# A change to a kernel

A Trainium2 kernel in raw Bass. Each change is traced through the code before it is run; then its result is given, and at the end why.

## The inputs

From the reference program:

~~~python
D_MODEL = 1024
BATCH = 1
SEQ = 512
DEPTH = 1
N_META = 16
RWKV_HEAD_DIM = 64
RWKV_HEADS = D_MODEL // RWKV_HEAD_DIM
RWKV_WIDTH = RWKV_HEADS * RWKV_HEAD_DIM
DECAY_LORA = 64
AAA_LORA = 64
GATE_LORA = 160
RWKV_LN_EPS = 64e-5
DIFF_HEAD_DIM = 64
DIFF_HEADS = D_MODEL // (2 * DIFF_HEAD_DIM)
DIFF_V_DIM = 2 * DIFF_HEAD_DIM
DIFF_QK_WIDTH = 2 * DIFF_HEADS * DIFF_HEAD_DIM
DIFF_V_WIDTH = DIFF_HEADS * DIFF_V_DIM
ROPE_THETA = 500000.0
ROPE_DIM = DIFF_HEAD_DIM // 4
D_FF = 4 * D_MODEL
N_BRANCH = 2
Q_BLOCK = 128
NORM_EPS = 1e-5
SUBLN_EPS = 1e-5
RWKV_COLS = 3 * RWKV_WIDTH + DECAY_LORA + AAA_LORA + GATE_LORA
DIFF_COLS = 2 * DIFF_QK_WIDTH + DIFF_V_WIDTH
GATE_COLS = N_BRANCH * D_MODEL
N_IN = RWKV_COLS + DIFF_COLS + GATE_COLS
_first_inputs = first_inputs
_narrow_inputs = first_inputs
CHUNK = 64
GDN_HEADS = 4
GDN_DK = 128
GDN_DV = 128
CONV_W = 4
GLA_HEADS = 4
GLA_DK = 64
GLA_DV = 128
GLA_RANK = 16
GLA_NORMALIZER = 16.0
HGRN_HEADS = 4
HGRN_EXPAND = 128
def setup_inputs(seed=0):
    out = dict(first_inputs(seed))
    for name, value in second_inputs(seed + 1).items():
        if name != "x":
            out[name + "_2"] = value
    for name, value in third_inputs(seed + 2).items():
        if name != "x":
            out[name + "_3"] = value
    return out
def setup_inputs(seed=0):
    import zlib
    import numpy as np
    out = dict(_drawn_inputs(seed))
    spreads = {}
    factors = {'gdn_dt_bias_2': 5.397,
     'norm_gain_3': 8.0,
     'b_forget_3': 8.0,
     'fox_qk_gain_3': 8.0,
     'moba_qk_gain_3': 8.0,
     'swa_qk_gain_3': 8.0,
     'sinks_3': 64.0,
     'rel_bias_3': 8.0}
    for name, (base, spread) in spreads.items():
        noise = np.random.default_rng([zlib.crc32(name.encode()), seed]).standard_normal(out[name].shape)
        drawn = base * np.exp(spread * noise) if base else spread * noise
        out[name] = __import__('jax').numpy.asarray(drawn.astype(out[name].dtype))
    for name, factor in factors.items():
        out[name] = (out[name] * factor).astype(out[name].dtype)
    return out
~~~

## The kernel

This version passes the check below. Parts that the changes do not touch are left out, as marked.

~~~python
import math
import numpy as np
import concourse.bass as bass
from concourse import mybir
F32 = mybir.dt.float32
F32R = mybir.dt.float32r
ALU = mybir.AluOpType
ACT = mybir.ActivationFunctionType
AXX = mybir.AxisListType.X
MUL, ADD, SUB, MAX, MIN = ALU.mult, ALU.add, ALU.subtract, ALU.max, ALU.min
# ... lines 11 to 17 stand in the diff
LATE = ("u1", "u2", "u4", "u8", "u16", "u32", "u64", "l1", "pl1", "pu1", "pu2", "pu4", "pu8", "pu16", "pid",
        "rst128", "sel16", "oh")
def constants():
    i = np.arange(128)
# ... lines 22 to 29 left out
    for l in LEVELS:
        same = (i[:, None] // (2 * l)) == (i[None, :] // (2 * l))
        up = same & (i[:, None] % (2 * l) < l) & (i[None, :] % (2 * l) >= l)
        c[f"u{l}"] = up * 1.0
# ... lines 34 to 76 left out
    P = {}
    def vec(name, a):
        a = np.asarray(a, np.float32).reshape(-1)
        P[name] = a.reshape(-1, 128).T
# ... lines 81 to 84 left out
        P[name] = z
    def rep(name, a):
        P[name] = np.broadcast_to(np.asarray(a, np.float32).reshape(1, -1), (128, np.asarray(a).size))
# ... lines 88 to 128 left out
def pack_weights(I):
    A = lambda n: np.asarray(I[n], np.float32).reshape(np.asarray(I[n]).shape[-2:]) if np.asarray(I[n]).ndim == 3 else np.asarray(I[n], np.float32)
# ... lines 131 to 149 left out
    at = {}
# ... lines 151 to 153 left out
        at[n] = w[:, off:off + s]
# ... lines 155 to 171 left out
    wg, wu, wd = [np.asarray(I[n])[0] for n in ("w_gate_2", "w_up_2", "w_down_2")]
# ... lines 173 to 180 left out
    at, off = {}, 0
    for n, s in zip("fq fk fv ff fg mq mk mv mg sq sk sv sg wq wk wv wg".split(),
                    (256, 256, 256, 4, 256, 256, 256, 256, 256, 256, 256, 256, 256, 256, 128, 128, 256)):
        at[n] = w[:, off:off + s]
# ... lines 185 to 207 left out
def layout(inputs):
    I = {k: np.asarray(v) for k, v in inputs.items()}
    x = np.concatenate([I["meta_tokens"], I["x"][0]], 0)
    xT = x.T.reshape(8, 128, T1).transpose(1, 0, 2).reshape(128, 8 * T1)
# ... lines 212 to 217 left out
class Book:
# ... lines 219 to 224 left out
    def up(self, sem, event, by=1):
        self.count[sem] = self.count.get(sem, 0) + by
        self.now[event] = (sem, self.count[sem])
        return self.sem(sem), by
# ... lines 229 to 235 left out
class Engine:
    def __init__(self, nc, eng, book, step):
        self.nc, self.eng, self.book, self.step, self.seen, self.work = nc, eng, book, step, {}, []
# ... lines 239 to 243 left out
    def own(self, ins, event):
        sem = self.of(event)
        ins.then_inc(*self.book.up(sem, event))
# ... lines 247 to 272 left out
    def act(self, out, a, f, *event, bias=0.0, scale=1.0, accum=None):
        if f in (ACT.Exp, ACT.Ln) and not self.logs:
            self.eng.preload_act_table_set("natural_log_exp_and_others")
            self.logs = True
        elif f in (ACT.Sigmoid, ACT.Silu, ACT.Tanh, ACT.Sqrt):
            self.logs = False
        self.own(self.eng.activation(out, a, f, bias=bias, scale=scale, accum_out=accum), event)
# ... lines 280 to 282 left out
    def copy(self, out, a, *event, scale=1.0):
        self.own(self.eng.activation(out, a, ACT.Copy, scale=scale), event)
class Vector(Engine):
    def tt(self, out, a, b, op, *event):
        self.own(self.eng.tensor_tensor(out, a, b, op), event)
# ... lines 288 to 292 left out
    def stt(self, out, a, s, b, op0, op1, *event):
        self.own(self.eng.scalar_tensor_tensor(out=out, in0=a, scalar=s, in1=b, op0=op0, op1=op1), event)
# ... lines 295 to 301 left out
        self.own(self.eng.tensor_reduce(out, a, AXX, op, negate=neg), event)
# ... lines 303 to 306 left out
class Tensor(Engine):
    def __init__(self, nc, eng, book, ps, ring, ident):
        super().__init__(nc, eng, book, "pe")
        self.ps, self.ring, self.ident = ps, ring, ident
        self.free, self.nbank, self.kept, self.slabs = [None] * 8, 0, set(), []
    def bank(self, n, *emptied):
        while (n == 2 and self.nbank % 2) or any((self.nbank + i) % 8 in self.kept for i in range(n)):
            self.nbank += 1
        b = self.nbank % 8
        self.nbank += n
        for i in range(b, b + n):
            if self.free[i]:
                self.wait_ge(*self.book.at(*self.free[i]))
            self.free[i] = emptied
        self.book.put(("bank",) + emptied, b)
        return b
    def keep(self, b, n=1):
        self.kept |= set(range(b, b + n))
    def drop(self, b, n=1):
        self.kept -= set(range(b, b + n))
# ... lines 327 to 336 left out
    def did(self, *event):
        sem = self.of(event)
        self.last_ins.then_inc(*self.book.up(sem, event))
# ... lines 340 to 342 left out
    def colsum(self, event, emptied, ones, srcs, T, of=()):
# ... lines 344 to 351 left out
    def mm3(self, outs, wh, wl, xh, xl, first, last):
        hw = xh.shape[1] // len(outs)
        for i, (a, x) in enumerate(((wh, xh), (wh, xl), (wl, xh))):
            for j, o in enumerate(outs):
                self.mm(o, a, x[:, j * hw:(j + 1) * hw], first and i == 0, last and i == 2)
def view(ps, b, n, T, m0=0, m1=128):
# ... lines 358 to 360 left out
def h2(ap):
    return ap.rearrange("p (a t) -> p a t", a=2)
class Memory:
    def __init__(self, nc, arena, ring, at):
        self.nc, self.arena, self.top, self.at, self.made = nc, arena, 0, at, {}
# ... lines 366 to 385 left out
    def __init__(self, K, name, offs, hi, behind=None):
        self.name, self.offs, self.behind = name, offs, behind
        self.highs, self.lows, self.after, self.then = 0, 0, [], None
# ... lines 389 to 398 left out
    A = K.A
# ... lines 400 to 409 left out
    V = K.V
# ... lines 411 to 415 left out
HALF = SLAB // 2
def pe_half(K, run, off):
    P, i = K.P, len(run.offs)
# ... lines 419 to 424 left out
    G, i = K.G, run.lows
# ... lines 426 to 459 left out
    P = K.P
# ... lines 461 to 466 left out
    P, T, todo = K.P, xh[0].shape[1], []
    for wh, wl, emptied, m in (first, second):
# ... lines 469 to 471 left out
        for n, (wh, wl, out, m) in enumerate(todo):
# ... lines 473 to 476 left out
    P, T = K.P, src.shape[1]
    P.wait_ge(*K.book.at(*of))
    P.mm(K.ps[:, 512 * b:512 * b + T], K.c["ones"], src, k == 0, k == 7)
def pe_lin3(K, run, i, emptied, xh, xl, of=(), nk=8, x0=0):
    P, T = K.P, xh[0].shape[1]
    n = 2 if T > 512 else 1
    wh, wl = pe_weights(K, run, i)
    b = P.bank(n, *emptied)
    outs = [K.ps[:, 512 * (b + j):512 * (b + j) + T // n] for j in range(n)]
    for k in range(nk):
        if x0 + k < len(of):
            P.wait_ge(*K.book.at(*of[x0 + k]))
        P.mm3(outs, wh(k), wl(k), xh[x0 + k], xl[x0 + k], k == 0, k == nk - 1)
    P.did("slab", run.name, i)
def pe_lin(K, off, done, emptied, x, T, m=128, of=()):
    P = K.P
# ... lines 493 to 502 left out
def out_of(K, n, T, *emptied, m0=0, m1=128):
    return view(K.ps, K.book.get(("bank",) + emptied, 0), n, T, m0, m1)
def bank_of(K, *emptied):
    return K.book.get(("bank",) + emptied, 0)
def act_squares(K, name, x, sq, T, of=()):
    A = K.A
# ... lines 509 to 512 left out
def pe_sum8(K, name, sq, T, of=None):
# ... lines 514 to 516 left out
    A, n = K.A, 2 if T > 512 else 1
    A.wait_ge(*K.book.at("sum", name))
    A.inv_root(h2(rs) if n == 2 else rs, out_of(K, n, T, "root", name), "root", name, scale=scale, bias=eps)
def dve_rms(K, name, x, wcol, out, T, rs, o0=0):
    V = K.V
# ... lines 522 to 524 left out
def pe_lnorm(K, name, x, sq, T, of=()):
    P = K.P
    P.colsum(("mean", name), ("centred", name, 7), K.c["ones"], [x[:, k * T:(k + 1) * T] for k in range(8)], T, of)
    pe_sum8(K, name, sq, T)
def dve_centre(K, name, x, T):
    V, n = K.V, 1
    V.wait_ge(*K.book.at("mean", name))
    for k in range(8):
        xs = x[:, k * T:(k + 1) * T]
# ... lines 534 to 537 left out
def dve_lnorm_parts(K, name, x, g, b_, hi, lo, T, rs):
    V = K.V
    dve_centre(K, name, x, T)
    V.wait_ge(*K.book.at("root", name))
    for k in range(8):
        xs = x[:, k * T:(k + 1) * T]
# ... lines 544 to 546 left out
def dve_lnorm(K, name, x, g, b_, out, T, rs):
    V = K.V
    dve_centre(K, name, x, T)
    V.wait_ge(*K.book.at("root", name))
    for k in range(8):
        xs = x[:, k * T:(k + 1) * T]
# ... lines 553 to 556 left out
def memory1(K):
    M, T, m = K.mem, T1, Bag()
    m.base = M.top
    m.hh, m.h = M(8 * T), M(8 * T)
    m.hh_r, m.h_r = M.rounded(m.hh, T), M.rounded(m.h, T)
    m.wr = Run(K, "heads", [], [])
    m.mark = M.top
    m.hres, m.sq, m.rs = M(8 * T), M(8 * T), M(T)
    late, M.limit = M.limit, M.arena.shape[1]
    M.top = m.mark
# ... lines 567 to 572 left out
    m.at, m.bt = m.pads[0][:, 0:T], m.pads[1][:, 0:T]
# ... lines 574 to 578 left out
    m.fin = [M(T) for _ in range(2)]
# ... lines 580 to 582 left out
    m.df = d = Bag()
    d.q, d.k, d.t1, d.t2, d.V, d.O = M(T), M(T), M(T), M(T), M(5 * 128), M(T)
    d.P = [M(T) for _ in range(4)]
    d.aw = [M(512) for _ in range(2)]
    d.am, d.sc = M(256), M(64)
    unit = M.top
    m.toks = {n: M(NCH * 128) for n in ("V", "B", "Kh", "At")}
    m.unit = []
    for _ in range(2):
# ... lines 592 to 594 left out
        u.ATp, u.Xp, u.XTp, u.M0, u.M1, u.Yp = [M(32 * NCH) for _ in range(6)]
        u.lead = M.arena[:, M.top - 3 * 32 * NCH:M.top - 32 * NCH].rearrange("p (c t) -> p c t", t=64)
        m.unit.append(u)
    for u in m.unit:
# ... lines 599 to 606 stand in the diff
    m.oy_r, m.od_r, m.oyh_r, m.odh_r = [M.rounded(q, T) for q in (m.oy, m.od, m.oyh, m.odh)]
    m.mg_r, m.mgh_r = m.oy_r, m.oyh_r
    m.wg = Run(K, "gates", run_of(27 * SLAB, 8) + [(g * SLAB, SLAB) for g in (61, 64, 67)] + run_of(68 * SLAB, 23), wh, [("rw_yc", NCH - 1, 7)] * 3)
    M.top = m.mark + 8 * T
    m.rs2 = M(T)
    m.rl = [M(T) for _ in range(2)]
    m.Hh, m.Hl = M(16 * T), M(16 * T)
    m.Hh_r, m.Hl_r = M.rounded(m.Hh, T), M.rounded(m.Hl, T)
    up, down = run_of(91 * SLAB, 32), run_of(123 * SLAB, 32)
    wh = wh[1:3] + wh[0:1]
# ... lines 617 to 623 stand in the diff
    K.P.mm3([K.ps[0:wh.shape[1], 512 * (b + j):512 * (b + j) + 264] for j in range(2)], wh, wl, m.hh_r[k], m.h_r[k], k == 0, k == 7)
BLK = ((0, 32), (32, 32), (64, CH - 64))
EH = math.exp(-0.5)
def p3(ap):
    return ap[0:CH, 0:32 * NCH].rearrange("p (c t) -> p c t", c=NCH)
def u3(ap):
    return ap[0:CH, 0:T1].rearrange("p (c t) -> p c t", c=NCH)
def v3(ap):
    return ap.rearrange("p (c t) -> p c t", c=NCH)
def blk(K, b, ci, rows=slice(0, CH), w=CH):
    o = 512 * (b + ci // 3) + (ci % 3) * w
    return K.ps[rows, o:o + w]
def part(K, b, ci, k, n, w=32):
    return K.ps[k:k + n, 512 * b + w * ci:512 * b + w * ci + w]
def pe_rwkv(K, m):
    P, at, ps, p, c, T = K.P, K.book.at, K.ps, K.p, K.c, T1
    for i, rows in enumerate((128, 128, 32)):
        b = P.bank(2, "lora_sh", i)
        for half in range(2):
            wh, wl, done = pe_half(K, m.wr, i * SLAB + half * HALF)
# ... lines 644 to 648 left out
    def prep(hp):
        for i, nme in enumerate("rkv"):
            b = P.bank(2, "rw_sh", hp, i)
            P.keep(b, 2)
            for half in range(2):
                wh, wl, done = pe_half(K, m.wr, (3 + 3 * hp + i) * SLAB + half * HALF)
# ... lines 655 to 700 left out
    P.beside, P.pace = pe_diff(K, m), 0.7
# ... lines 702 to 704 left out
    for hp in range(8):
# ... lines 706 to 729 left out
        for nme, l, r in (("Ak", m.kt, m.at), ("Mb", m.bt, d.rt), ("Mk", m.kt, d.rt)):
            b2 = [P.bank(2, "rw_masked", nme, hp, hh) for hh in range(2)]
            for ci in range(NCH):
                S = slice(CH * ci, CH * ci + CH)
# ... lines 734 to 773 left out
        for hh in range(2):
# ... lines 775 to 778 left out
            for ci in range(NCH):
                I = slice(32 * ci, 32 * ci + 32)
                P.mm(part(K, bz, ci, 32, 32), u.XTp[B_, I], u.Yp[B_, I])
            P.did("rw_inv", "Z", 32, hp, hh)
            for ci in range(NCH):
                I = slice(32 * ci, 32 * ci + 32)
# ... lines 785 to 821 left out
        by = P.bank(2, "rw_y", hp)
        P.keep(by, 2)
        P.wait_ge(*at("rw_wt", hp))
        for ci in range(NCH):
            S = slice(CH * ci, CH * ci + CH)
# ... lines 827 to 835 left out
            if ci < NCH - 1:
                b = P.bank(1, "rw_s", ci + 1, hp)
                for hh in range(2):
                    u, R = m.unit[hh], slice(64 * hh, 64 * hh + 64)
                    C = slice(128 * ci + 64 * hh, 128 * ci + 64 * hh + 64)
# ... lines 841 to 846 left out
            for hh in range(2):
                u, R = m.unit[hh], slice(64 * hh, 64 * hh + 64)
                C = slice(128 * ci + 64 * hh, 128 * ci + 64 * hh + 64)
                heads.append((u, R, C, blk(K, by, ci, R)))
                P.wait_ge(*at("rw_masked", "Mk", hp, hh))
                P.wait_ge(*(at("rw_us", ci, hp, hh) if ci else at("rw_u0", hp, hh)))
            for u, R, C, o in heads:
                P.mm(o, m.toks["V"][0:CH, C], u.Mk[0:CH, S], True, False)
            for u, R, C, o in heads:
                P.mm(o, u.U0[0:CH, 64 * ci:64 * ci + 64], u.Mb[0:CH, S], False, ci == 0)
            for u, R, C, o in heads if ci else ():
                P.mm(o, so[R, :], d.rt[R, S], False, True)
            P.did("rw_yc", ci, hp)
            P.advance()
        P.drain()
        P.drop(by, 2)
        f = finish(hp)
# ... lines 864 to 879 stand in the diff
            gate(g, k)
    P.drain()
    for _ in P.beside:
        pass
    P.pace = 0.0
    P.stage_end("pe", "heads")
    for g in range(2):
        gate(g, 2)
def act_rwkv(K, m):
    A, at, ps, p, T = K.A, K.book.at, K.ps, K.p, T1
    for k in range(8):
        A.wait_ge(*at("normed", "mix", k))
        A.copy(m.hh_r[k][:], m.h[:, k * T:k * T + T], "h_hi", k)
    A.wait_ge(*at("shz"))
    for i, rows in enumerate((128, 128, 32)):
        A.wait_ge(*at("lora", i))
        A.copy(h2(m.sh[i][0:rows, 1:T + 1]), out_of(K, 2, T, "lora_sh", i, m1=rows), "lora_sh", i)
# ... lines 897 to 920 left out
        A.act(m.e, m.cum, ACT.Exp, scale=EH)
# ... lines 922 to 925 left out
    def finish(hp):
        y, s1 = m.fin
        A.wait_ge(*at("rw_yc", NCH - 1, hp))
        if hp:
            A.wait_ge(*at("oy_kept", hp - 1))
# ... lines 931 to 940 left out
    A.beside, A.pace = act_diff(K, m), 0.7
# ... lines 942 to 1013 left out
    A.pace = 0.0
# ... lines 1015 to 1017 left out
def dve_rwkv(K, m):
    V, at, ps, p, c, T = K.V, K.book.at, K.ps, K.p, K.c, T1
# ... lines 1020 to 1077 left out
    def finish(hp):
        d = m.sets[hp % 2]
        col = slice(hp, hp + 1)
        y, s1 = m.fin
# ... lines 1082 to 1095 left out
    V.beside, V.pace = dve_diff(K, m), 0.7
# ... lines 1097 to 1189 left out
    V.pace = 0.0
# ... lines 1191 to 1197 left out
def pe_diff(K, m):
    P, at, ps, c, T, d = K.P, K.book.at, K.ps, K.c, T1, m.df
    def lin(i, emptied):
        b = P.bank(2, *emptied)
        P.keep(b, 2)
        for half in range(2):
            wh, wl, done = pe_half(K, m.wr, (35 + i) * SLAB + half * HALF)
# ... lines 1205 to 1218 left out
        half = []
# ... lines 1220 to 1290 left out
    A, at, ps, c, T, d = K.A, K.book.at, K.ps, K.c, T1, m.df
# ... lines 1292 to 1351 left out
def dve_diff(K, m):
    V, at, ps, c, p, T, d, lam = K.V, K.book.at, K.ps, K.c, K.p, T1, m.df, m.lam
# ... lines 1354 to 1379 left out
    for hd in range(8):
        for i, nme in enumerate("qk"):
# ... lines 1382 to 1385 left out
            if hd and i == 0:
                V.wait_ge(*at("od_kept", hd - 1))
            V.tt(d.t1, x, c["cos"], MUL)
            yield
            V.wait_ge(*at("df_rot", nme, hd))
            V.tt(h2(d.t2), out_of(K, 2, T, "df_sin", nme, hd), h2(c["sin"]), MUL, "df_sin", nme, hd)
            V.tt(x, d.t1, d.t2, ADD, "df_roped", nme, hd)
# ... lines 1393 to 1402 left out
        V.stt(d.t1, d.O, lam[:, 5:6], d.t1, MUL, MUL, "df_od", hd)
        yield
def pool_heads(K, m, oy, od):
    G, at, T = K.G, K.book.at, T1
# ... lines 1407 to 1419 stand in the diff
    G.wait_ge(*at("end", "act", "heads"))
# ... lines 1421 to 1427 stand in the diff
def branch_slab(k):
    return 8 + k if k < 3 else 4 + 3 * k
def pe_gates(K, m):
    for k in range(8):
        pe_lin3(K, m.wg, k, ("orw", k), m.oyh_r, m.oy_r, [("oy_low" if third(j) else "oy_split", j) for j in range(8)])
# ... lines 1433 to 1455 stand in the diff
            A.wait_ge(*at("merged", k - 3))
            act_gate(K, m, g, k)
        act_next(K, m.wg, branch_slab(k))
    for k in range(8):
        act_next(K, m.wg, 26 + k)
        if k:
            act_widened(K, m, k - 1)
        if k > 5:
            act_hi(K, m.wm, k - 6)
# ... lines 1465 to 1476 stand in the diff
    for k in range(8):
        oy = m.oy[:, k * T:k * T + T]
        V.wait_ge(*at("oy_in", k // 4))
        if third(k):
            V.cp(m.oyh_r[k][:], oy, "oy_hi", k)
        else:
            split_dve(V, m.oyh_r[k][:], oy, m.oy_r[k][:], "oy_split", k)
    for k in range(8):
        dve_next(K, m.wg, k)
        for j in (2 * k - 8, 2 * k - 7) if k > 3 else ():
            V.wait_ge(*at("od_in"))
            V.cp(m.odh_r[j][:], m.od[:, j * T:j * T + T], "od_hi", j)
    for k in range(8):
        S = slice(k * T, k * T + T)
        s0, s1 = m.sg[2 * (k % 3)], m.sg[2 * (k % 3) + 1]
        for i in range(branch_slab(k) - (2 if k > 2 else 0), branch_slab(k) + 1):
            dve_next(K, m.wg, i)
        V.wait_ge(*at("gate", 0, k))
        V.wait_ge(*at("orw", k))
# ... lines 1496 to 1502 stand in the diff
    for k in range(8):
        xs = m.orw[:, k * T:k * T + T]
        dve_next(K, m.wg, 26 + k)
        if k:
            dve_widened(K, m, k - 1)
        if k == 7:
# ... lines 1509 to 1523 stand in the diff
            G.wait_ge(*at("oy_hi", k))
            G.tt(m.oy_r[k][:], m.oy[:, S], m.oyh_r[k][:], SUB, "oy_low", k)
    for k in range(8):
        G.wait_ge(*at("od_hi", k))
        G.tt(m.od_r[k][:], m.od[:, k * T:k * T + T], m.odh_r[k][:], SUB, "od_low", k)
    for k in range(8):
# ... lines 1530 to 1546 stand in the diff
                    kx = 8 * g + kk
                    P.wait_ge(*at("H_split", half, kx))
                    P.mm3(outs, wh(kk), wl(kk), m.Hh_r[kx], m.Hl_r[kx], kx == 0, kx == 15)
                P.did("slab", "mlp", i)
                i += 1
            if half:
                for kk in (k - 1,) if k < 7 else (6, 7):
                    if kk == 0:
                        bs, bm = P.bank(1, "floor"), P.bank(1, "centred", "ln0", 7)
                        P.keep(bs)
                        P.keep(bm)
                    if kk >= 0:
                        S = slice(kk * T2, kk * T2 + T2)
                        P.wait_ge(*at("xsq", kk))
                        P.mm(K.ps[:, 512 * bs:512 * bs + 512], K.c["ones"], m.sqx[:, S], kk == 0, kk == 7)
                        P.mm(K.ps[:, 512 * bm:512 * bm + 512], K.c["ones"], m.out[:, S], kk == 0, kk == 7)
    P.did("xsums")
    P.also("mean", "ln0")
# ... lines 1565 to 1571 stand in the diff
            S = slice(k * T, k * T + T)
            act_next(K, m.wm, i)
            if i == 1:
                act_root(K, "mlp", m.rs2, T, 1.0 / 1024, K.c["eps5"])
# ... lines 1576 to 1578 left out
        for k in range(8):
            for g in range(2):
                act_next(K, m.wm, i)
                if k == 0 and g == 0:
                    act_squared(K, m, half, 15)
                i += 1
            if half and k:
                act_finished(K, m, k - 1)
    act_finished(K, m, 7)
# ... lines 1588 to 1606 stand in the diff
            dve_next(K, m.wm, i)
            if i == 0:
                V.wait_ge(*at("root", "mlp"))
            if k:
                dve_hidden(K, m, half, k - 1)
# ... lines 1612 to 1618 stand in the diff
            for g in range(2):
                dve_next(K, m.wm, i)
                if k == 0 and g == 0:
# ... lines 1622 to 1631 stand in the diff
    pe_sum8(K, "mix", m.sq, T1)
    pe_rwkv(K, m)
    pe_gates(K, m)
    pe_mlp(K, m)
def act_block1(K, m):
    K.A.wait_ge(*K.book.at("x_in"))
    act_squares(K, "mix", m.hres, m.sq, T1)
    act_root(K, "mix", m.rs, T1, 1.0 / 1024, K.c["eps5"])
# ... lines 1640 to 1642 left out
def dve_block1(K, m):
    V, T = K.V, T1
    V.wait_ge(*K.book.at("root", "mix"))
    for k in range(9):
        if k < 8:
            S = slice(k * T, k * T + T)
            V.stt(m.h[:, S], m.hres[:, S], K.p["nmix"][:, k:k + 1], m.rs, MUL, MUL, "normed", "mix", k)
        if k:
            V.wait_ge(*K.book.at("h_hi", k - 1))
            V.tt(m.h_r[k - 1][:], m.h[:, (k - 1) * T:k * T], m.hh_r[k - 1][:], SUB, "h_low", k - 1)
# ... lines 1653 to 1660 left out
    M, T, m = K.mem, T2, Bag()
# ... lines 1662 to 1665 left out
    m.G = {n: M(16) for n in ("be", "nbe", "v", "sp", "g", "cu", "to", "ec", "el", "eks", "bec", "ea", "s", "s2")}
# ... lines 1667 to 1669 left out
    U.q, U.k, U.v, U.g, U.er, U.D, U.DT, U.A, U.AT, U.XT = [M(T) for _ in range(10)]
    U.M, U.VB, U.KB, U.KS, U.qi, U.u, U.wT, U.n0, U.n1 = [M(T) for _ in range(9)]
# ... lines 1672 to 1677 left out
    W.t0, W.t1, W.n0, W.n1, W.n2 = [M(T) for _ in range(5)]
    m.W = W
    m.V, m.Gt, m.acc = [M(T) for _ in range(2)], [M(T) for _ in range(2)], [M(T) for _ in range(2)]
    m.Sg, m.el = [M(128) for _ in range(2)], M(8)
    m.L = {n: M(4) for n in ("m", "e", "r", "lb", "om", "llb", "l1")}
    M.top = (M.top + 7) // 8 * 8
    m.spare, m.sg = M.top, m.rs
    m.hh = [M(T) for _ in range(6)] + [K.c["rst88"][:, 0:T], K.c["oh"]]
    m.hh_r = [M.rounded(q, T)[0] for q in m.hh]
    wh = [K.p[n] for n in ("w2a2", "g2a", "g2b")] + [K.c["cossin"][:, 0:1024]]
    m.wx = Run(K, "mixers", [], wh)
    w0 = N1 * SLAB
    M.top = mark
    m.Oh, m.bg = M(12 * T), M(24 * T)
    assert M.top <= m.spare
    m.h_r, m.O_r, m.Oh_r, m.y_r = [M.rounded(q, T) for q in (m.h, m.O, m.Oh, x)]
    m.wb = Run(K, "branches", [(w0 + 46 * SLAB + k * (SLAB + 512), 512) for k in range(24)] + run_of(w0 + 81 * SLAB, 8),
               wh)
    M.top = mark
    m.xh = m.O[:, 0:8 * T]
    m.xt, m.xs, m.hot, m.ysb = M(8 * T), M(16 * T), M(4 * T), [M(1024) for _ in range(2)]
# ... lines 1699 to 1704 left out
    wh = [M(1024), M(1024), m.O[:, 10 * T:12 * T]]
# ... lines 1706 to 1715 left out
    M.top = m.start
# ... lines 1717 to 1738 left out
def pe_mixers(K, m):
    P, at, ps, c, p, T, U, W = K.P, K.book.at, K.ps, K.c, K.p, T2, m.U, m.W
# ... lines 1741 to 1744 left out
    def glin(off, done, emptied):
        b = P.bank(1, *emptied)
        P.keep(b)
        for half in range(2):
            wh, wl, over = pe_half(K, m.wx, off + half * HALF)
            for k in range(4):
                kx = 4 * half + k
# ... lines 1752 to 1779 left out
    for half in range(2):
        wh, wl, over = pe_half(K, m.wx, w0 + half * HALF)
        qh, ql, q_over = pe_half(K, m.wx, w0 + SLAB + half * HALF)
        for k in range(4):
            kx = 4 * half + k
            P.wait_ge(*at("normed", "ln0", kx))
# ... lines 1786 to 1797 left out
        P.last_ins = P.eng.transpose(bk(b)[:, 24:32], m.LR[32:40, J4[3]], c["ident"][32:40, 32:40])
# ... lines 1799 to 2001 left out
    def gates():
        for i in range(24):
            b = P.bank(1, "b_gate", i)
            P.keep(b)
            for half in range(2):
                wh, wl, over = pe_half(K, m.wx, w0 + 45 * SLAB + i * (SLAB + 512) + half * HALF)
                for k in range(4):
                    kx = 4 * half + k
# ... lines 2010 to 2018 left out
def act_mixers(K, m, bg):
    A, at, ps, c, p, T, U, W, G = K.A, K.book.at, K.ps, K.c, K.p, T2, m.U, m.W, m.G
# ... lines 2021 to 2040 left out
    def gate_out():
        if made:
# ... lines 2043 to 2047 left out
            A.eng.dma_start(bg[:, i * T:i * T + T], m.sg).then_inc(*K.book.up("b_kept", ("b_kept", i), by=16))
# ... lines 2049 to 2173 left out
        A.act(x, x, ACT.Exp, scale=-1.0)
# ... lines 2175 to 2231 left out
    V, at, ps, c, p, T, U, W, G = K.V, K.book.at, K.ps, K.c, K.p, T2, m.U, m.W, m.G
# ... lines 2233 to 2480 left out
    G, at, W = K.G, K.book.at, m.W
# ... lines 2482 to 2521 left out
    A, at, T = K.A, K.book.at, T2
# ... lines 2523 to 2536 left out
    V, at, T = K.V, K.book.at, T2
# ... lines 2538 to 2575 left out
def pool_branches(K, m, bg):
    G, at, T = K.G, K.book.at, T2
# ... lines 2578 to 2581 left out
    for n in range(4):
        k0, k1 = GATE_PART.index(n), 8 - GATE_PART[::-1].index(n)
        S = slice(3 * k0 * T, 3 * k1 * T)
        G.eng.dma_start(m.bg[:, S], bg[:, S]).then_inc(*K.book.up("b_gates%d" % n, ("b_gates", n), by=16))
# ... lines 2586 to 2589 left out
def pe_experts(K, m):
    P, at, ps, c, T = K.P, K.book.at, K.ps, K.c, T2
# ... lines 2592 to 2615 left out
        for half in range(2):
# ... lines 2617 to 2645 left out
    def up(g, i, *emptied):
        wh, wl = pe_weights(K, m.we, i)
        b = P.bank(1, *emptied)
        for k in range(8):
            xs = m.xs_r[8 * (g % 2) + k]
            P.wait_ge(*at("e_xs", g, k))
            P.mm3([bk(b)[:, 0:256]], wh(k), wl(k), xs[:, 0:256], xs[:, 256:512], k == 0, k == 7)
        P.did("slab", "experts", i)
    def down(g):
# ... lines 2655 to 2657 left out
        for kk in range(8):
# ... lines 2659 to 2661 left out
            P.wait_ge(*at("e_H", g, kk))
            wh, wl = m.we.hi[i % 3], K.ring_r[n % RING]
            for n in range(4):
                S, C = slice(128 * (n // 2), 128 * (n // 2) + 128), slice(512 * (n % 2), 512 * (n % 2) + 512)
# ... lines 2666 to 2698 left out
def act_experts(K, m, yd):
    A, at, T = K.A, K.book.at, T2
# ... lines 2701 to 2707 left out
    for half in range(2):
# ... lines 2709 to 2718 left out
    for g in range(GROUPS):
# ... lines 2720 to 2734 left out
        for kk in range(8):
# ... lines 2736 to 2742 left out
        for s in range(2):
# ... lines 2744 to 2746 left out
            A.eng.dma_start(yd[r0:r0 + 128, :], m.ysb[s]).then_inc(*K.book.up("yst%d" % s, ("e_st", g, s), by=16))
# ... lines 2748 to 2755 left out
def dve_experts(K, m):
    V, at, T, R, p = K.V, K.book.at, T2, m.R, K.p
    dve_first(K, m.we)
    V.wait_ge(*at("root", "ln1"))
    for k in range(9):
        if k < 8:
            S = slice(k * T, k * T + T)
# ... lines 2763 to 2780 left out
    for g in range(GROUPS):
        for e in range(4):
# ... lines 2783 to 2790 left out
            for f in range(2):
                kx = 2 * e + f
                S = slice(256 * kx, 256 * kx + 256)
# ... lines 2794 to 2798 left out
            if g == GROUPS - 1:
                S = slice(1024 * e, 1024 * e + 1024)
# ... lines 2801 to 2807 left out
        for kk in range(8):
# ... lines 2809 to 2828 left out
    V, at, R, p = K.V, K.book.at, m.R, K.p
# ... lines 2830 to 2852 left out
    V, at, R, p = K.V, K.book.at, m.R, K.p
# ... lines 2854 to 2858 left out
        before, here, all_ = cu[:, 12 + 4 * j:16 + 4 * j], cu[:, 4 * j:4 * j + 4], cu[:, 16 + 4 * j:20 + 4 * j]
# ... lines 2860 to 2869 left out
    V, at, R, p = K.V, K.book.at, m.R, K.p
# ... lines 2871 to 2899 left out
def pool_experts(K, m, table, wall, slots, yd):
    G, at = K.G, K.book.at
    G.wait_ge(*at("end", "dve", "branches"))
    G.eng.dma_start(m.slot, slots).then_inc(*K.book.up("r_slots", ("r_slots",), by=16))
# ... lines 2904 to 2906 left out
    for n, (off, size, done) in enumerate(K.P.slabs):
        if off is None:
            slot = n % RING
            G.wait_ge(*at(*K.P.slabs[n - RING][2]))
            G.eng.indirect_dma_start(K.ring[:, slot * SLAB:slot * SLAB + SLAB], None, by_row,
                                     bass.IndirectOffsetOnAxis(ap=m.place[:, 4:5], axis=0),
                                     element_offset=(done[2] - 96) * SLAB).then_inc(*K.book.up("gslot%d" % slot, ("slot%d" % slot, n), by=16))
# ... lines 2914 to 2917 left out
        G.eng.indirect_dma_start(m.yt[j], None, yd, bass.IndirectOffsetOnAxis(ap=m.place[:, j:j + 1], axis=0)).then_inc(
            *K.book.up("got%d" % j, ("e_got", j), by=16))
# ... lines 2920 to 2927 left out
    A, at, T = K.A, K.book.at, T2
# ... lines 2929 to 2937 left out
def dve_block2(K, m):
    K.V.wait_ge(*K.book.at("con_late"))
    V, at, T = K.V, K.book.at, T2
    dve_centre(K, "ln0", m.x, T)
    V.wait_ge(*at("floor"))
# ... lines 2943 to 2945 left out
    for k in range(9):
        if k < 8:
            xs = m.x[:, k * T:k * T + T]
# ... lines 2949 to 2959 left out
KIND = ("fox", "fox", "moba", "moba", "stick", "stick", "swa", "swa")
def memory3(K, x):
    M, T, m = K.mem, T2, Bag()
# ... lines 2963 to 2972 left out
        d.q, d.k, d.V, d.g, d.s0, d.s1, d.P0, d.P1, d.t0, d.t1, d.t2, d.t3 = [M(T) for _ in range(12)]
# ... lines 2974 to 3021 left out
def pe_block3(K, m):
# ... lines 3023 to 3027 left out
    def glin(off, done, emptied):
        b = P.bank(1, *emptied)
        P.keep(b)
        for half in range(2):
            wh, wl, over = pe_half(K, m.wz, off + half * HALF)
            for k in range(4):
                kx = 4 * half + k
# ... lines 3035 to 3171 left out
    for half in range(2):
        fh, fl, f_over = pe_half(K, m.wz, w0 + half * HALF)
        qh, ql, q_over = pe_half(K, m.wz, w0 + SLAB + half * HALF)
        for k in range(4):
            kx = 4 * half + k
# ... lines 3177 to 3179 left out
            P.wait_ge(*at("fx_low", kx))
# ... lines 3181 to 3188 left out
    for k in range(8):
        b = P.bank(1, "out_sum", k)
        for half in range(2):
            wh, wl, over = pe_half(K, m.wz, w0 + (32 + k) * SLAB + half * HALF)
# ... lines 3193 to 3198 left out
def act_block3(K, m):
# ... lines 3200 to 3228 left out
    def softmax_pair(t):
        kind, d, hd = KIND[t], of_tile(m, t)[0], 2 * (t % 2)
# ... lines 3231 to 3307 left out
    for k in range(8):
        xs = m.x[:, k * T:k * T + T]
# ... lines 3310 to 3320 left out
def dve_block3(K, m):
# ... lines 3322 to 3326 left out
    def qk_tile(t, n, gain):
        d = of_tile(m, t)[0]
        x, s1 = (d.q, d.s1) if n == "q" else (d.k, d.P1)
# ... lines 3330 to 3350 left out
    def softmax_pair(t):
        kind, d, hd = KIND[t], of_tile(m, t)[0], 2 * (t % 2)
# ... lines 3353 to 3398 left out
    def sticks(t):
# ... lines 3400 to 3405 left out
        for r in range(2):
            for j in range(4):
                W = 512 - 128 * j
                s0, s1 = (d.s0, d.s1) if j % 2 == 0 else (d.P0, d.P1)
                s0, s1, z, lk = s0[:, 0:W], s1[:, 0:W], m.Zk[j][:, 0:W], m.Lk[j][:, 0:W]
# ... lines 3411 to 3463 left out
    for k in range(8):
        xs = m.x[:, k * T:k * T + T]
        V.wait_ge(*at("out_lin", k))
        V.tt(xs, xs, out_of(K, 1, T, "out_sum", k), ADD, "out_sum", k)
def pool_block3(K, m, skew):
# ... lines 3469 to 3471 left out
    for i in range(8):
        W, skewed = m.vec[i].shape[1], "skewed%d" % i
        G.wait_ge(*K.book.at("tb_v", i))
        eng.dma_start(skew[i][0:128 * W].rearrange("(p w) -> p w", w=W), m.vec[i]).then_inc(*K.book.up(skewed, (skewed, i), by=16))
    for i in range(8):
# ... lines 3477 to 3480 left out
        eng.dma_start(m.table[i][:, 0:n], line).then_inc(*K.book.up(table, (table, i), by=16))
    while m.wz.lows < len(m.wz.offs):
        pool_half(K, m.wz)
def layout_engines(nc, book, xT, out, con, par, wall, slots, at, blocks=(1, 2, 3)):
# ... lines 3485 to 3505 left out
    assert at["con"]["oh"][0] + 512 == at["ncon"] and at["con"]["sel16"][0] + 2560 == at["ncon"]
    o = at["con"]["cos"][0]
    K.c["cossin"] = cb[:, o:o + 2 * T1]
# ... lines 3509 to 3512 left out
    for i, (k, v) in enumerate(small):
        K.c[k] = eps[:, i:i + 1]
    m1 = memory1(K)
    m2 = memory2(K, m1.out)
# ... lines 3517 to 3524 stand in the diff
    with nc.Block() as block:
        @block.tensor
        def _(eng):
# ... lines 3528 to 3531 left out
            if 1 in blocks:
                pe_block1(K, m1)
# ... lines 3534 to 3538 left out
        def _(eng):
# ... lines 3540 to 3543 left out
            if 1 in blocks:
                act_block1(K, m1)
# ... lines 3546 to 3563 left out
        def _(eng):
            K.G = Vector(nc, eng, book, "pool")
            def late_constants():
                n = late - 512
                eng.dma_start(cl[:, 0:n], con[:, early:early + n]).then_inc(*book.up("con_late", ("con_late",), by=16))
            def table():
# ... lines 3570 to 3572 left out
                eng.dma_start(K.c["oh"], con[:, o:o + n]).then_inc(*book.up("con_oh", ("con_oh",), by=16))
            if 1 in blocks:
                pool_block1(K, m1, oy, od, late_constants)
# ... lines 3576 to 3580 left out
        def _(eng):
            sp = Engine(nc, eng, book, "sp")
            eng.dma_start(cb, con[:, 0:early]).then_inc(*book.up("con", ("con",), by=16))
            eng.dma_start(pb, par).then_inc(*book.up("par", ("par",), by=16))
            if 1 in blocks:
                eng.dma_start(m1.hres, xT).then_inc(*book.up("x_in", ("x_in",), by=16))
            else:
                eng.dma_start(m1.out, xT).then_inc(*book.up("x_in", ("x_in",), by=16))
            slabs = K.P.slabs
            for n, (off, size, done) in enumerate(slabs):
                if n >= RING and off is not None:
                    sp.wait_ge(*book.at(*slabs[n - RING][2]))
                if off is None:
                    continue
                slot = n % RING
# ... lines 3596 to 3602 stand in the diff
def program(nc, scratch, xT, out, con, par, wall, slots, at, blocks=(1, 2, 3)):
    first = Book(scratch[0], {})
    layout_engines(scratch[0], first, *scratch[1:], at, blocks)
    second = Book(nc, first.now)
    layout_engines(nc, second, xT, out, con, par, wall, slots, at, blocks)
    assert second.now == first.now
# ... lines 3609 to 3614 left out
def tensors(nc, arrays):
    d = [nc.dram_tensor(k, list(v.shape), F32, kind="ExternalInput").ap() for k, v in arrays.items()]
    out = nc.dram_tensor("out_0", [128, 8 * 512], F32, kind="ExternalOutput").ap()
    return [d[0], out, *d[1:]]
def kernel(**inputs):
    import concourse.bacc as bacc
    from concourse.bass_utils import run_bass_kernel_spmd as run
    xT, con, par, w = layout(inputs)
# ... lines 3623 to 3639 left out
~~~

## The check

Each version is built for the chip and then run in the instruction-level simulator with its race detector on. The run must end, and the outputs must be finite and agree with the reference within bounds. A version can fail by a data race, a semaphore race, a deadlock, NaN or inf, wrong values, a read of memory that it has not written, or a refusal by the build. The simulator fills memory that was never written with NaN and refuses most reads of bytes that still belong to an earlier tile. The race detector takes semaphore waits and drains, with what follows from them, as order. Queue order serves between TensorE's matmuls and transposes, except in the row-tile case below; on another engine it does not order a compute instruction's write after an earlier compute instruction's read, whatever the distance. It also counts as data races, when nothing orders them, two engines on one PSUM bank and 32-partition quadrant, reads included; two matmuls from different row tiles of one tiling mode into one bank and quadrant; and two Pool instructions in which different Q7 cores both read or both write the same 16 partitions, the cores being counted from each operand's start partition. A wait on an engine's compute instruction covers its earlier compute instructions. Most reads of SBUF or PSUM bytes last written under another tensor's name are refused, padding included.

## Change 1, to the kernel above

~~~diff
--- before.py
+++ after.py
@@ -11,7 +11,7 @@
 RING = 5
 U32 = mybir.dt.uint32
 SLAB = 1024
-T1, T2 = 528, 512
+T1, T2, META = 528, 512, 16
 CH, NCH = 88, 6
 ALPHA = 2.0 ** 0.25
 LEVELS = (1, 2, 4, 8, 16, 32, 64)
@@ -599,8 +599,10 @@
         u.AV, u.U0 = M(NCH * 64), M(NCH * 64)
     M.limit = late
     M.top = m.mark
+    m.hx_r, m.lx_r = [[q[:, META:T] for q in x] for x in (m.hh_r, m.h_r)]
+    T = T2
     m.orw, m.od, m.oyh, m.oy, m.odh = [M(8 * T) for _ in range(5)]
-    assert M.top >= unit
+    M.top = (max(M.top, unit) + 7) // 8 * 8
     m.sg = [M(T) for _ in range(6)]
     wh = [M(1024) for _ in range(3)]
     m.mg, m.mgh = m.oy, m.oyh
@@ -617,7 +619,7 @@
     m.wm = Run(K, "mlp", [x for half in range(2) for x in up[16 * half:16 * half + 16] +
                           [down[4 * k + 2 * half + g] for k in range(8) for g in range(2)]], wh, [("slab", "gates", 31 + i) for i in range(3)])
     m.out = m.hh[:, 0:4096]
-    m.sqx, m.floor = m.h[:, 0:4096], m.rl[0][:, 0:T2]
+    m.sqx, m.floor = m.h[:, 0:4096], m.rl[0]
     M.top = m.base + 8 * 512
     return m
 def pe_terms(K, m, b, wh, wl, k):
@@ -864,16 +866,17 @@
         next(f)
         P.work.append(f)
     def gate(g, k):
-        b = P.bank(2, "gate", g, k)
-        P.keep(b, 2)
+        b = P.bank(1, "gate", g, k)
+        P.keep(b)
         for half in range(2):
             wh, wl, done = pe_half(K, m.wr, (59 + 3 * k + g) * SLAB + half * HALF)
             for kk in range(4):
-                pe_terms(K, m, b, wh(kk), wl(kk), 4 * half + kk)
+                kx = 4 * half + kk
+                P.mm3([ps[:, 512 * b:512 * b + T2]], wh(kk), wl(kk), m.hx_r[kx], m.lx_r[kx], kx == 0, kx == 7)
             P.did(*done)
             if half:
                 P.also("gate_lin", g, k)
-                P.drop(b, 2)
+                P.drop(b)
             P.advance_both()
     for k in range(2):
         for g in range(2):
@@ -1407,13 +1410,13 @@
     for taken, what, i in m.wr.after:
         while m.wr.lows < min(taken + 3, len(m.wr.offs)):
             pool_half(K, m.wr)
-        S = slice(T * i, T * i + T)
+        S = slice(T2 * i, T2 * i + T2)
         if what == "od":
             G.wait_ge(*at("df_od", i))
-            G.eng.dma_start(od[:, S], m.df.t1).then_inc(*K.book.up("od_kept", ("od_kept", i), by=16))
+            G.eng.dma_start(od[:, S], m.df.t1[:, META:T]).then_inc(*K.book.up("od_kept", ("od_kept", i), by=16))
         else:
             G.wait_ge(*at("rw_out", i))
-            G.eng.dma_start(oy[:, S], m.fin[0]).then_inc(*K.book.up("oy_kept", ("oy_kept", i), by=16))
+            G.eng.dma_start(oy[:, S], m.fin[0][:, META:T]).then_inc(*K.book.up("oy_kept", ("oy_kept", i), by=16))
     while m.wr.lows < len(m.wr.offs):
         pool_half(K, m.wr)
     G.wait_ge(*at("end", "pe", "heads"))
@@ -1421,7 +1424,7 @@
     G.wait_ge(*at("end", "dve", "heads"))
     G.wait_ge(*at("oy_kept", 7))
     for n in range(2):
-        S = slice(4 * n * T, 4 * n * T + 4 * T)
+        S = slice(4 * n * T2, 4 * n * T2 + 4 * T2)
         G.eng.dma_start(m.oy[:, S], oy[:, S]).then_inc(*K.book.up("oy_in%d" % n, ("oy_in", n), by=16))
     G.wait_ge(*at("od_kept", 7))
     G.eng.dma_start(m.od, od).then_inc(*K.book.up("od_in", ("od_in",), by=16))
@@ -1433,23 +1436,23 @@
     for k in range(8):
         if k > 2:
             for g in range(2):
-                pe_lin3(K, m.wg, 2 + 3 * k + g, ("gate", g, k), m.hh_r, m.h_r)
+                pe_lin3(K, m.wg, 2 + 3 * k + g, ("gate", g, k), m.hx_r, m.lx_r)
                 K.P.also("gate_lin", g, k)
         pe_lin3(K, m.wg, branch_slab(k), ("branch", k), m.odh_r, m.od_r, [("od_low", j) for j in range(8)])
     for k in range(8):
         pe_lin3(K, m.wg, 26 + k, ("hres", k), m.mgh_r, m.mg_r, [("mg_low", j) for j in range(8)])
 def act_gate(K, m, g, k):
     K.A.wait_ge(*K.book.at("gate_lin", g, k))
-    K.A.act(h2(m.sg[2 * (k % 3) + g]), out_of(K, 2, T1, "gate", g, k), ACT.Sigmoid, "gate", g, k)
+    K.A.act(m.sg[2 * (k % 3) + g], out_of(K, 1, T2, "gate", g, k), ACT.Sigmoid, "gate", g, k)
 def act_gates(K, m):
-    A, at, T = K.A, K.book.at, T1
+    A, at, T = K.A, K.book.at, T2
     act_first(K, m.wg)
     A.wait_ge(*at("end", "pe", "heads"))
     A.wait_ge(*at("end", "dve", "heads"))
     for k in range(8):
         act_next(K, m.wg, k)
         A.wait_ge(*at("slab", "gates", k))
-        A.copy(h2(m.orw[:, k * T:k * T + T]), out_of(K, 2, T, "orw", k), "orw", k)
+        A.copy(m.orw[:, k * T:k * T + T], out_of(K, 1, T, "orw", k), "orw", k)
     for k in range(8):
         for g in range(2) if k > 2 else ():
             act_next(K, m.wg, 2 + 3 * k + g)
@@ -1465,12 +1468,12 @@
     act_widened(K, m, 7)
     act_hi(K, m.wm, 2)
 def act_widened(K, m, k):
-    A, xs, T = K.A, m.orw[:, k * T1:k * T1 + T1], T1
+    A, xs, T = K.A, m.orw[:, k * T2:k * T2 + T2], T2
     A.wait_ge(*K.book.at("hres", k))
-    A.copy(m.hh_r[k][:], xs, "h2_hi", k, scale=K.p["nmlp"][:, k:k + 1])
+    A.copy(m.hx_r[k], xs, "h2_hi", k, scale=K.p["nmlp"][:, k:k + 1])
     A.act(m.odh[:, k * T:k * T + T], xs, ACT.Square, "sq", "mlp", k)
 def dve_gates(K, m):
-    V, at, T = K.V, K.book.at, T1
+    V, at, T = K.V, K.book.at, T2
     V.wait_ge(*at("end", "pe", "heads"))
     V.wait_ge(*at("end", "act", "heads"))
     dve_first(K, m.wg)
@@ -1496,7 +1499,7 @@
         V.tt(s0, s0, m.orw[:, S], MUL)
         V.wait_ge(*at("gate", 1, k))
         V.wait_ge(*at("slab", "gates", branch_slab(k)))
-        V.tt(h2(s1), h2(s1), out_of(K, 2, T, "branch", k), MUL, "branch", k)
+        V.tt(s1, s1, out_of(K, 1, T, "branch", k), MUL, "branch", k)
         V.tt(m.mg[:, S], s0, s1, ADD, "merged", k)
         V.cp(m.mgh_r[k][:], m.mg[:, S], "mg_hi", k)
     V.wait_ge(*at("x_again"))
@@ -1509,15 +1512,15 @@
             dve_lo(K, m.wm, 0)
             dve_lo(K, m.wm, 1)
         V.wait_ge(*at("slab", "gates", 26 + k))
-        V.tt(h2(xs), h2(xs), out_of(K, 2, T, "hres", k), ADD, "hres", k)
+        V.tt(xs, xs, out_of(K, 1, T, "hres", k), ADD, "hres", k)
     dve_widened(K, m, 7)
     dve_lo(K, m.wm, 2)
 def dve_widened(K, m, k):
     V = K.V
     V.wait_ge(*K.book.at("h2_hi", k))
-    V.stt(m.h_r[k][:], m.orw[:, k * T1:k * T1 + T1], K.p["nmlp"][:, k:k + 1], m.hh_r[k][:], MUL, SUB, "h2_low", k)
+    V.stt(m.lx_r[k], m.orw[:, k * T2:k * T2 + T2], K.p["nmlp"][:, k:k + 1], m.hx_r[k], MUL, SUB, "h2_low", k)
 def pool_gates(K, m):
-    G, at, T = K.G, K.book.at, T1
+    G, at, T = K.G, K.book.at, T2
     for k in range(8):
         S = slice(k * T, k * T + T)
         if third(k):
@@ -1530,17 +1533,17 @@
         G.wait_ge(*at("mg_hi", k))
         G.tt(m.mg_r[k][:], m.mg[:, k * T:k * T + T], m.mgh_r[k][:], SUB, "mg_low", k)
 def pe_mlp(K, m):
-    P, at, T = K.P, K.book.at, T1
+    P, at, T = K.P, K.book.at, T2
     i = 0
     for half in range(2):
         for k in range(16):
-            pe_lin3(K, m.wm, i, ("relu", half, k), m.hh_r, m.h_r, [("h2_low", j) for j in range(8)])
+            pe_lin3(K, m.wm, i, ("relu", half, k), m.hx_r, m.lx_r, [("h2_low", j) for j in range(8)])
             i += 1
             if i == 2:
                 pe_sum8(K, "mlp", m.odh, T)
         for k in range(8):
-            b = P.bank(2, "h3", half, k)
-            outs = [K.ps[:, 512 * (b + j):512 * (b + j) + 264] for j in range(2)]
+            b = P.bank(1, "h3", half, k)
+            outs = [K.ps[:, 512 * b:512 * b + T]]
             for g in range(2):
                 wh, wl = pe_weights(K, m.wm, i)
                 for kk in range(8):
@@ -1565,7 +1568,7 @@
     P.drop(bs)
     P.drop(bm)
 def act_mlp(K, m):
-    A, at, T = K.A, K.book.at, T1
+    A, at, T = K.A, K.book.at, T2
     i = 0
     for half in range(2):
         for k in range(16):
@@ -1588,19 +1591,19 @@
     A.wait_ge(*at("xsums"))
     A.act(m.floor, out_of(K, 1, T2, "floor"), ACT.Copy, "floor", scale=1e-5 / 1024, bias=1e-10)
 def act_squared(K, m, half, k):
-    A, S = K.A, slice(k * T1, k * T1 + T1)
+    A, S = K.A, slice(k * T2, k * T2 + T2)
     A.wait_ge(*K.book.at("relu", half, k))
     if half and k == 0:
         A.wait_ge(*K.book.at("slab", "mlp", 31))
     A.act(m.Hl[:, S], m.rl[k % 2], ACT.Square, "H_sq", half, k)
     A.copy(m.Hh_r[k][:], m.Hl[:, S], "H_hi", half, k)
 def act_finished(K, m, k):
-    A, xs = K.A, m.orw[:, k * T1 + 16:k * T1 + T1]
+    A, xs = K.A, m.orw[:, k * T2:k * T2 + T2]
     A.wait_ge(*K.book.at("h3", 1, k))
     A.copy(m.out[:, k * T2:k * T2 + T2], xs, scale=K.p["fin"][:, k:k + 1])
     A.act(m.sqx[:, k * T2:k * T2 + T2], xs, ACT.Square, "xsq", k)
 def dve_mlp(K, m):
-    V, at, T, p = K.V, K.book.at, T1, K.p
+    V, at, T, p = K.V, K.book.at, T2, K.p
     i = 0
     for half in range(2):
         for k in range(16):
@@ -1612,7 +1615,7 @@
             V.wait_ge(*at("slab", "mlp", i))
             if half or k > 1:
                 V.wait_ge(*(at("H_sq", half, k - 2) if k > 1 else at("H_sq", 0, 14 + k)))
-            V.stt(h2(m.rl[k % 2]), out_of(K, 2, T, "relu", half, k), 0.0, h2(m.rs2), MAX, MUL, "relu", half, k)
+            V.stt(m.rl[k % 2], out_of(K, 1, T, "relu", half, k), 0.0, m.rs2, MAX, MUL, "relu", half, k)
             i += 1
         for k in range(8):
             xs = m.orw[:, k * T:k * T + T]
@@ -1622,10 +1625,10 @@
                     dve_hidden(K, m, half, 15)
                 i += 1
             V.wait_ge(*at("slab", "mlp", i - 1))
-            V.tt(h2(xs), h2(xs), out_of(K, 2, T, "h3", half, k), ADD, "h3", half, k)
+            V.tt(xs, xs, out_of(K, 1, T, "h3", half, k), ADD, "h3", half, k)
     V.stage_end("dve", "block1")
 def dve_hidden(K, m, half, k):
-    V, S = K.V, slice(k * T1, k * T1 + T1)
+    V, S = K.V, slice(k * T2, k * T2 + T2)
     V.wait_ge(*K.book.at("H_hi", half, k))
     V.tt(m.Hl_r[k][:], m.Hl[:, S], m.Hh_r[k][:], SUB, "H_split", half, k)
 def pe_block1(K, m):
@@ -3517,8 +3520,8 @@
     m2.floor = m1.floor
     K.mem.limit += at["con"]["sel16"][0] - early
     m3 = m2.third = memory3(K, m1.out)
-    od = nc.dram_tensor("od", [128, 8 * T1], F32, kind="Internal").ap()
-    oy = nc.dram_tensor("oy", [128, 8 * T1], F32, kind="Internal").ap()
+    od = nc.dram_tensor("od", [128, 8 * T2], F32, kind="Internal").ap()
+    oy = nc.dram_tensor("oy", [128, 8 * T2], F32, kind="Internal").ap()
     yd = nc.dram_tensor("yd", [1280, 1024], F32, kind="Internal").ap()
     bg = nc.dram_tensor("bg", [128, 24 * T2], F32, kind="Internal").ap()
     skew = [nc.dram_tensor(f"skew{i}", [128 * 640], F32, kind="Internal").ap() for i in range(8)]
@@ -3596,7 +3599,7 @@
                 eng.dma_start(ring[:, slot * SLAB:slot * SLAB + size], wall[:, off:off + size]).then_inc(*book.up("slot%d" % slot, ("slot%d" % slot, n), by=16))
                 if slabs[n][2] == ("slab", "gates", 27):
                     sp.wait_ge(*book.at("merged", 7))
-                    eng.dma_start(m1.orw, xT).then_inc(*book.up("x_again", ("x_again",), by=16))
+                    eng.dma_start(m1.orw.rearrange("p (k t) -> p k t", t=T2), xT.rearrange("p (k t) -> p k t", t=T1)[:, :, META:T1]).then_inc(*book.up("x_again", ("x_again",), by=16))
             sp.wait_ge(*book.at("out_sum", 7))
             eng.dma_start(out, m1.out).then_inc(*book.up("stored", ("stored",), by=16))
             sp.wait_ge(*book.at("stored"))
~~~

### Trace

1. The diff, in order.
   - Constants: `META = 16`.
   - `memory1`: `hx_r`/`lx_r` are columns 16:528 of `hh_r`/`h_r`. `T` becomes 512 for `orw` through `Hl`. The assert on `unit` becomes a maximum rounded to 8. `floor` is all of `rl[0]`.
   - Head gates: one PSUM bank of 512 columns instead of two of 264.
   - `pool_heads`: DRAM `od`/`oy` take columns 16:528, at stride 512.
   - Gates and MLP on PE, ACT, DVE and Pool: width 512, one bank, no `h2`.
   - DRAM `od`/`oy` shrink, and the `x_again` DMA becomes a strided 3-D copy.

2. Is each token column the right one? The old `act_finished` took `k * T1 + 16:k * T1 + T1`, so only tokens 16 to 527 left the block. After the heads, the printed steps act per column: gates, projections, squares, column sums over features, relu and adds. In `pool_heads` the name `T` is still T1, so `m.fin[0][:, META:T]` has 512 columns and fills `oy[:, 512*i:512*i+512]`; i=7 fills 3584:4096. The reload of `n=1` reads 2048:4096. `x_again` reads, for k=7, columns 3712:4224 of `xT` and writes `orw` 3584:4096. All streams are aligned on token 16.

3. `hx_r` is built before `T = T2`, while T is 528: 16:528 is 512 columns. The tensors behind it keep the names of `hh_r`/`h_r`. The heads write all 528 columns through "h_hi" and "h_low", so the gate reads bytes written under that name. `act_widened` writes `hx_r[k]` and the MLP reads the same views. Start offset 64 bytes is a multiple of 4. This closes.

4. Can one bank hold the result? 512 fp32 is 2 KiB, one bank by the Trainium skill's PSUM page. `pe_lin3` with T=512 gives n=1 and one output of 512; `mm3` gives hw=512. The first term has `first` true only at k=0, i=0, and the second and third terms follow in the same bank. In `gate`, `kx` runs 0..3 then 4..7, so the start is kx=0 and the stop kx=7. In the MLP down path kx runs 0..15 over two slabs. No other group opens in that bank, since `bank` advances and `keep(b)` covers the interleaved calls in `gate`.

5. Does the bank rotation deadlock or spin? During a head gate one bank is kept where two were, inside the same pair, so a `bank(2)` call has no fewer pairs open. Two adjacent gates can share a pair, so rotation is slower and reuse waits refer to older work. In the gates and MLP, eight single banks replace four pairs. In the last half `bs` and `bm` stay kept, leaving six singles; `h3` events of DVE empty them. ACT's own order of the first gates stands in left-out lines; nothing printed makes a wait newer.

6. PE may now run eight results ahead. Was a buffer guarded only by the four-pair limit?
   - `sg`: ACT waits "merged" k-3 explicitly.
   - `rl`: DVE waits "H_sq" k-2.
   - `mg` over `oy`: DVE waits the branch slab, at least 8, issued after all eight "orw" reads; the skill says matmuls complete in program order.
   - `hx_r` rewritten: ACT waits "hres" k, whose DVE add waits slab 26+k, later than every gate.
   - `Hh` in half 1: the write waits relu(1,k), hence slab 32+k, after all of half 0; k=0 also has slab 31.
   - `out` over `hh`: ACT waits "h3", 1, k, after all up slabs.
   Every guard is by event.

7. Memory from `mark`. `orw` 0:4096, `od` 4096:8192, `oyh` 8192:12288, `oy` 12288:16384, `odh` 16384:20480. The old end was 21120 and passed the assert, so unit ≤ 21120 and the new top is at most that. `sg` starts no lower than `unit`, so it never enters the difference heads' buffers. Its 3072 columns may cover `toks` (4*768 = 3072) and then `wh` begins at least at unit+3072. Are those still read? `wg` waits ("rw_yc", 5, 7), PE's last printed reads of `V`, `U0`, `Mb`, `Mk`; a gate result follows them in PE order. The end of `wh` is no higher than before, so space cannot run out there.

8. MLP overlay. `rs2` 4096:4608, `rl` 4608:5632, `Hh` 5632:13824, `Hl` 13824:22016. `wh` starts at 20480+3072 = 23552 or later, so it is clear. `Hl[5]` starts at 13824+2560 = 16384, exactly `odh`, which holds the squares. ACT writes `Hl[5]` after relu(0,5), which needs slab 5, after `pe_sum8` issued at i==2. `Hl[4]` stops at 16384. The old numbers meet at 16896 in the same way.

9. Could an in-flight "od_kept" 7 DMA from `df.t1` be overwritten? `t1` lies 5680 to 5152 columns below `unit`. Of the last `od_kept` and `oy_kept`, Pool awaits only `oy_kept` 7 before `oy_in`. If unit is in 20480..21120, `t1` starts in 14800..15440 and ends by 15968, inside the second half of `oy` in both layouts (old second half 14784:16896, new 14336:16384). The exposure to `oy_in` 1 is thus unchanged. For a smaller `unit` the left-out sizes decide; no printed line shows a new conflict.

10. `floor` moves from mark+4752 to mark+4608 and must survive until block 2 reads it. DVE waits "floor" there before normalising; the sizes of block 2's first buffers are left out, and the shift is 144 columns. Nothing printed writes it between.

11. Aliases and alignment. `rounded` with width 512 is already made at the start of `hh` for `x` in block 2 beside the 528-wide one, so two widths at one start work. `sg` is rounded to 8 elements, 32 bytes. `mg` is written plainly over `oy_r` before its reads, as its own names require.

12. Operands. `V.stt(m.rl, psum, 0.0, m.rs2, ...)` has one PSUM tensor, legal for VectorE. ACT reads PSUM and writes SBUF. The `x_again` pattern keeps partitions in dim 0 and has contiguous 2048-byte runs; it waits "merged" 7, after the last read of old `orw`. DVE waits "x_again" before the adds.

13. Weighing: no certain fault appears. The riskiest new access is `sg`/`wh` and the H buffers at their moved places; `M.top = (max(M.top, unit) + 7) // 8 * 8` closes the first, and the chain from `pe_sum8` to relu(0,5) the second. What remains is hidden layout around `df.t1` and `floor`. The forecast is a pass.

Verdict before the run: it passes the check (chance of passing: 83 in 100).

### Result

The version passed the check. It also gave the right result on a Trainium2 chip.

## Why change 1 passed

A near version was refused by the build:

~~~text
AssertionError: SBUF tensor arena_39052_1024_112 offset=193200 not aligned to 32
  line 3518, in layout_engines: m1 = memory1(K)
  line 611, in memory1: m.wg = Run(K, "gates", run_of(27 * SLAB, 8) + [(g * SLAB, SLAB) for g in (61, 64, 67)] + run_of(68 * SLAB, 23), wh, [("rw_yc", NCH - 1, 7)] * 3)
  line 389, in __init__: self.hi = [K.mem.rounded(q, SLAB)[0] for q in hi]
  line 378, in rounded: self.made[name, c, width] = self.nc.alloc_sbuf_tensor_at(
~~~

From that version to this one:

~~~diff
--- before.py
+++ after.py
@@ -603,5 +603,5 @@
     T = T2
     m.orw, m.od, m.oyh, m.oy, m.odh = [M(8 * T) for _ in range(5)]
-    M.top = max(M.top, unit)
+    M.top = (max(M.top, unit) + 7) // 8 * 8
     m.sg = [M(T) for _ in range(6)]
     wh = [M(1024) for _ in range(3)]
@@ -1604,5 +1604,5 @@
     A.act(m.sqx[:, k * T2:k * T2 + T2], xs, ACT.Square, "xsq", k)
 def dve_mlp(K, m):
-    V, at, T, p = K.V, K.book.at, T1, K.p
+    V, at, T, p = K.V, K.book.at, T2, K.p
     i = 0
     for half in range(2):
@@ -1629,5 +1629,5 @@
     V.stage_end("dve", "block1")
 def dve_hidden(K, m, half, k):
-    V, S = K.V, slice(k * T1, k * T1 + T1)
+    V, S = K.V, slice(k * T2, k * T2 + T2)
     V.wait_ge(*K.book.at("H_hi", half, k))
     V.tt(m.Hl_r[k][:], m.Hl[:, S], m.Hh_r[k][:], SUB, "H_split", half, k)
~~~

The fragile place is the start of `sg` and `wh`. The rule comes from the message: a tensor made by `rounded` must start at a multiple of 32 bytes.

In the near version, `M.top = max(M.top, unit)` left `wh[0]` at column 39052. The message gives 193200 bytes, which is 16 past a multiple of 32. The arena therefore starts at 193200 - 4 * 39052 = 36992, a multiple of 32, so columns must be multiples of 8. Since 39052 - 6 * 512 = 35980, `sg` began there, 4 past a multiple of 8. The blocks from `m.base` to `odh` are all multiples of 8 columns, and `m.hh` itself goes through `rounded`. The odd 4 therefore came from `unit`, whose own sizes are left out.

`M.top = (max(M.top, unit) + 7) // 8 * 8` gives 35984, so `wh[0]` starts at 39056, byte 193216 = 32 * 6038.

The kernel before the change took `M.top` from five blocks of `8 * 528`, and `assert M.top >= unit` held, so `unit` never set the start.

The other two differing hunks bring `dve_mlp` and `dve_hidden` to `T2`. The near version stopped in `memory1`, so its effect with `T1` there was not run.

The trace in hindsight. The deciding place is touched in steps 7, 11 and 13. Step 11 has "`sg` is rounded to 8 elements, 32 bytes", but ties it to no tensor that needs it, and step 13 credits the same line with keeping `sg` and `wh` off moved buffers. That `wh` passes through `rounded` and that `unit` is no multiple of 8 was not reached.

The message settles the condition of step 9: `unit` lies above mark+20480, and the old assert puts it at or below mark+21120. Steps 5, 9 and 10 rested partly on left-out lines. The pass settles those doubts for the simulator: bank rotation, `df.t1` and `floor`. For the chip, only the right result of its run is known.

To carry over. When a change shortens blocks in a hand-laid SBUF arena and lets another mark set the next start, check that start against the builder's 32-byte alignment for every later tensor placed at a fixed address, as well as checking for overlap.
